# A change to a kernel

A Trainium2 kernel in Tile for eight cores. Each change is traced through the code before it is run; then its result is given, and at the end why.

## The inputs

From the reference program:

~~~python
D_MODEL = 1024
BATCH = 1
SEQ = 512
DEPTH = 1
CHUNK = 64
HEAD_DIM = 64
Q_BLOCK = 128
A_HEADS = 4
A_QK = A_HEADS * 2 * HEAD_DIM
A_WIDTH = A_HEADS * 2 * HEAD_DIM
B_HEADS = 8
B_KV_HEADS = 2
B_WINDOW_CHUNKS = 2
B_WIDTH = B_HEADS * HEAD_DIM
B_KV = B_KV_HEADS * HEAD_DIM
C_HEADS = 8
C_LEFT_CHUNKS = 8
C_WIDTH = C_HEADS * HEAD_DIM
C_MAX_REL = 256
C_REL_SIZE = C_MAX_REL + CHUNK
T5_BUCKETS = 32
T5_MAX_DIST = 128
D_FF = 2816
CONV_W = 3
N_BRANCHES = 3
EPS = 1e-6
NEG_INF = -1e30
IN_SIZES = [A_QK, A_QK, A_WIDTH, B_WIDTH, B_KV, B_KV, C_WIDTH, C_WIDTH, C_WIDTH]
IN_COLS = sum(IN_SIZES)
SPLIT_POINTS = [int(v) for v in np.cumsum(IN_SIZES)[:-1]]
kernel_name = "hybrid_gated_streaming_encoder"
_drawn_inputs = setup_float32
def setup_float32(seed: int = 0) -> dict:
    key = jax.random.key(0)
    ks = jax.random.split(key, 24)
    def nrm(k, shape, scale):
        return jax.random.normal(k, shape, jnp.float32) * scale
    return {
        'x': nrm(ks[0], (BATCH, SEQ, D_MODEL), 1.0),
        'w_in': nrm(ks[1], (DEPTH, D_MODEL, IN_COLS), D_MODEL ** -0.5),
        'lambda_q1': nrm(ks[2], (DEPTH, HEAD_DIM), 0.1),
        'lambda_k1': nrm(ks[3], (DEPTH, HEAD_DIM), 0.1),
        'lambda_q2': nrm(ks[4], (DEPTH, HEAD_DIM), 0.1),
        'lambda_k2': nrm(ks[5], (DEPTH, HEAD_DIM), 0.1),
        'subln_g': 1.0 + nrm(ks[6], (DEPTH, 2 * HEAD_DIM), 0.02),
        't5_table': nrm(ks[7], (T5_BUCKETS, A_HEADS + B_HEADS), 0.5),
        'sinks': nrm(ks[8], (DEPTH, B_HEADS), 0.5),
        'c_rel_table': nrm(ks[9], (DEPTH, C_REL_SIZE, C_HEADS), 0.5),
        'w_proj_a': nrm(ks[10], (DEPTH, A_WIDTH, D_MODEL), A_WIDTH ** -0.5),
        'w_proj_b': nrm(ks[11], (DEPTH, B_WIDTH, D_MODEL), B_WIDTH ** -0.5),
        'w_proj_c': nrm(ks[12], (DEPTH, C_WIDTH, D_MODEL), C_WIDTH ** -0.5),
        'w_gate': nrm(ks[13], (DEPTH, D_MODEL, N_BRANCHES * D_MODEL), D_MODEL ** -0.5),
        'b_gate': nrm(ks[14], (DEPTH, N_BRANCHES * D_MODEL), 0.1),
        'w_out': nrm(ks[15], (DEPTH, D_MODEL, D_MODEL), D_MODEL ** -0.5),
        'g_pre_mix': 1.0 + nrm(ks[16], (DEPTH, D_MODEL), 0.02),
        'g_post_mix': 1.0 + nrm(ks[17], (DEPTH, D_MODEL), 0.02),
        'g_pre_ffn': 1.0 + nrm(ks[18], (DEPTH, D_MODEL), 0.02),
        'g_post_ffn': 1.0 + nrm(ks[19], (DEPTH, D_MODEL), 0.02),
        'w_ffn_up': nrm(ks[20], (DEPTH, D_MODEL, 2 * D_FF), D_MODEL ** -0.5),
        'conv_w': nrm(ks[21], (DEPTH, CONV_W, 2 * D_FF), CONV_W ** -0.5),
        'conv_b': nrm(ks[22], (DEPTH, 2 * D_FF), 0.02),
        'w_ffn_down': nrm(ks[23], (DEPTH, D_FF, D_MODEL), D_FF ** -0.5),
    }
def setup_float32(seed=0):
    import zlib
    import numpy as np
    out = dict(_drawn_inputs(seed))
    spreads = {}
    factors = {'subln_g': 3.289,
     'sinks': 64.0,
     'g_post_mix': 3.477,
     'g_pre_ffn': 3.493,
     'g_post_ffn': 17.39,
     'conv_b': 3.564}
    for name, (base, spread) in spreads.items():
        noise = np.random.default_rng([zlib.crc32(name.encode()), seed]).standard_normal(out[name].shape)
        drawn = base * np.exp(spread * noise) if base else spread * noise
        out[name] = __import__('jax').numpy.asarray(drawn.astype(out[name].dtype))
    for name, factor in factors.items():
        out[name] = (out[name] * factor).astype(out[name].dtype)
    return out
def setup_inputs():
    return {k: jnp.asarray(v).astype(jnp.bfloat16) for k, v in setup_float32(0).items()}
~~~

## The kernel

This version passes the check below. Parts that the changes do not touch are left out, as marked.

~~~python
import numpy as np
import ml_dtypes
import concourse.bass as bass
from concourse import mybir
BF = mybir.dt.bfloat16
F32 = mybir.dt.float32
AF = mybir.ActivationFunctionType
OP = mybir.AluOpType
GROUPS = [list(range(8))]
NEG = -1e30
def input_shard_spec():
    return {"w_ffn_down": (None, ("core_a", "core_b", "hbm"), None)}
def _consts():
    ident = np.eye(128, dtype=np.float32)
    anti = ident[::-1].copy()
    p = np.arange(128)
    quarter = (p[:, None] % 32 == p[None, :] % 32).astype(np.float32) / 1024.0
    mats = np.concatenate([ident, anti, quarter], axis=1).astype(ml_dtypes.bfloat16)
    rel = np.arange(640) - 511
    n = np.abs(rel)
    large = 8 + sum((n >= b).astype(np.int64) for b in (12, 16, 23, 32, 46, 64, 91))
    bucket = np.where(rel > 0, 16, 0) + np.where(n < 8, n, large)
# ... lines 23 to 43 left out
def kernel(tc, ins, outs):
# ... lines 45 to 59 left out
    ):
        def keep(name, shape, dt=BF, tag=None):
            return kp.tile(shape, dt, name=name, tag=tag or name)
        def bank():
            return pp.tile([128, 512], F32, name="bank", tag="bank")
        def tbank():
            return pp.tile([128, 1024], BF, name="tbank", tag="bank")
        xt = [keep(f"xt{h}", [128, 2, 1024], tag=f"xd{h}") for h in range(2)]
        mats = keep("mats", [128, 384])
        ident, anti, quart_b = mats[:, 0:128], mats[:, 128:256], mats[:, 256:384]
# ... lines 70 to 76 left out
        t5 = keep("t5", [32, 9])
        btab = keep("btab", [64, 1792])
        crel = keep("crel", [64, 5, 2])
        sel = keep("sel", [128, 4, 128])
        lamr = keep("lamr", [128, 4, 64])
# ... lines 82 to 98 left out
        wd = keep("wd", [128, 3, 1024])
        def conv_loads():
            for g in range(2):
                s0 = pg * 352 + 2816 * g
                r0 = 12 * g
                for j in range(3):
                    nc.gpsimd.dma_start(
                        crows[r0 + 2 * j : r0 + 2 * j + 2, :],
                        cw[j, bass.ds(s0, 256)].rearrange("(m c) -> m c", c=128),
                    )
                nc.gpsimd.dma_start(crows[r0 + 6 : r0 + 9, 0:96], cw[:, bass.ds(s0 + 256, 96)])
                nc.gpsimd.dma_start(
                    crows[r0 + 9 : r0 + 11, :], cb[0, bass.ds(s0, 256)].rearrange("(m c) -> m c", c=128)
                )
                nc.gpsimd.dma_start(crows[r0 + 11 : r0 + 12, 0:96], cb[:, bass.ds(s0 + 256, 96)])
        def load_cols(dst, src, start, n):
            nc.sync.dma_start(dst, src[:, bass.ds(start, n)].rearrange("(k p) c -> p k c", p=128))
        def first_loads():
            nc.vector.memset(warm[:], 0.0)
            nc.vector.memset(ones[:], 1.0)
            nc.vector.memset(crows[:], 0.0)
            nc.gpsimd.memset(nhalf[:], -0.5)
            for a in range(2):
                nc.sync.dma_start(xt[0][:, a, :], x[128 * a : 128 * a + 128, :])
            nc.scalar.dma_start(grow1[:], ins["g_pre_mix"][:, :])
            nc.scalar.dma_start(mats[:], mats_d[:, :])
            nc.scalar.dma_start(
                btab[:], onehot_d[bass.ds(pa // 4, 1), :].rearrange("o (p c) -> (o p) c", p=64)
            )
            nc.gpsimd.dma_start(
                crel[:], ins["c_rel_table"][0][:, bass.ds(pg % 4 * 2, 2)].rearrange("(j p) h -> p j h", p=64)
            )
            nc.gpsimd.dma_start(t5[:], ins["t5_table"][:, bass.ds(pg % 4, 9)])
            load_cols(wq[:], w_in, base, 128)
            load_cols(wk[:], w_in, base + 512, 128)
            nc.sync.dma_start(xt[1][:], x[256:512, :].rearrange("(a p) d -> p a d", p=128))
        def qkb_loads():
            load_cols(wqkb[:, :, 0:64], w_in, ps * 64 + 1536, 64)
            load_cols(wqkb[:, :, 64:128], w_in, (ps // 4) * 64 + 2048, 64)
        def lam_loads():
            nc.gpsimd.dma_start(sel[:], sel_d[bass.ds(pg, 1), :].to_broadcast([128, 512]))
            nc.gpsimd.dma_start(sink_b[:], ins["sinks"][0:1, bass.ds(pg, 1)].to_broadcast([128, 1]))
            nc.gpsimd.dma_start(
                rows[0:3, :], ins["b_gate"][0].rearrange("(b c) -> b c", c=1024)[:, bass.ds(pg * 128, 128)]
            )
            nc.gpsimd.dma_start(rows[3:4, :], ins["subln_g"][:, :])
            for j, nm in enumerate(("lambda_q1", "lambda_k1", "lambda_q2", "lambda_k2")):
                nc.gpsimd.dma_start(lamr[:, j, :], ins[nm][0:1, :].to_broadcast([128, 64]))
        def second_loads():
            load_cols(wv[:, :, 0:128], w_in, base + 1024, 128)
            load_cols(wv[:, :, 128:192], w_in, (ps // 4) * 64 + 2176, 64)
            for b in range(3):
                load_cols(wg[:, :, b, :], w_gate, ps * 128 + 1024 * b, 128)
            for dst, nm, rowp in ((wpb, "w_proj_b", 64), (wpa, "w_proj_a", 128), (wpc, "w_proj_c", 128)):
                nc.sync.dma_start(
                    dst[:], ins[nm][0][:, bass.ds(ps * 128, 128)].rearrange("(k p) c -> p k c", p=rowp)
                )
            nc.sync.dma_start(expand[:], expand_d[:, :].rearrange("r (g p) -> r g p", g=3))
            for j, nm in enumerate(("g_post_mix", "g_pre_ffn", "g_post_ffn")):
                nc.sync.dma_start(grow_in[4 * j : 4 * j + 4, :], ins[nm][0].rearrange("(q c) -> q c", c=256))
            nc.sync.dma_start(wo[:], ins["w_out"][0].rearrange("(k p) c -> p k c", p=128))
            for h in range(2):
                xsrc = x[bass.ds(ps * 16 + 256 * h, 16), :]
                nc.sync.dma_start(
                    xn[h][:],
                    bass.AP(xsrc.tensor, xsrc.offset, [[128 * 1024, 2], [1024, 16], [1, 1024]]),
                )
            for g in range(2):
                load_cols(wu[:, :, 352 * g : 352 * g + 352], ins["w_ffn_up"][0], ps * 352 + 2816 * g, 352)
            nc.sync.dma_start(wd[:, 0:2, :], ins["w_ffn_down"][0][0:256, :].rearrange("(m p) c -> p m c", p=128))
            nc.sync.dma_start(wd[0:96, 2, :], ins["w_ffn_down"][0][256:352, :])
        grow = {nm: keep("row_" + nm, [128, 256]) for nm in ("g_post_mix", "g_pre_ffn", "g_post_ffn")}
        def expand_rows():
            for j, nm in enumerate(("g_post_mix", "g_pre_ffn", "g_post_ffn")):
                pb = bank()
                nc.tensor.matmul(pb[:, 0:256], expand[:, j, :], grow_in[:], start=True, stop=True)
                nc.scalar.activation(grow[nm][:], pb[:, 0:256], AF.Copy, scale=0.5 if j == 0 else 1.0)
# ... lines 176 to 190 left out
        hs = [[keep(f"hs{g}{m}", [128, 514]) for m in range(3)] for g in range(2)]
        def late_consts():
            nc.vector.tensor_copy(quart[:], quart_b)
            for g in range(2):
                for m in range(3):
                    nc.gpsimd.memset(hs[g][m][:, 0:2], 0.0)
        def rsqrt(dst, src, eps):
            if eps:
                nc.vector.tensor_scalar(dst, src, eps, None, OP.add)
            nc.gpsimd.tensor_tensor(dst, dst, nhalf[:, 0 : dst.shape[-1]], OP.pow)
        def run(*gens):
            live = list(gens)
            while live:
                for g in list(live):
                    try:
                        next(g)
                    except StopIteration:
                        live.remove(g)
        def warm_up(n):
            pb = bank()
            for _ in range(n):
                nc.tensor.matmul(pb[:, :], warm[:, 0:128], warm[:], start=True, stop=True)
        ut = [keep(f"ut{h}", [128, 8, 256]) for h in range(2)]
        xss = {}
        xgs = {}
        def g_bcast():
            for j in range(2):
                pb = bank()
                nc.tensor.matmul(pb[:], ones[:], grow1[:, 512 * j : 512 * j + 512], start=True, stop=True)
                nc.vector.tensor_copy(grow_b[:, 512 * j : 512 * j + 512], pb[:])
        def x_stats(h):
            ss = wp.tile([128, 2], F32, name="xss")
            for a in range(2):
                ja = wp.tile([128, 1024], BF, name="junka", tag="pt")
                nc.scalar.activation(ja[:], xt[h][:, a, :], AF.Square, scale=1.0 / 32.0, accum_out=ss[:, a : a + 1])
                nc.gpsimd.tensor_scalar(ss[:, a : a + 1], ss[:, a : a + 1], 1e-6, None, OP.add)
                nc.gpsimd.tensor_tensor(ss[:, a : a + 1], ss[:, a : a + 1], nhalf[:, 0:1], OP.pow)
            xss[h] = ss
        def x_g(h):
            xgs[h] = []
            for a in range(2):
                nc.vector.tensor_tensor(xt[h][:, a, :], xt[h][:, a, :], grow_b[:], OP.mult)
        xs_t = {}
        def x_scale(h):
            for a in range(2):
                xs = wp.tile([128, 1024], BF, name="xs")
                nc.vector.tensor_scalar(xs[:], xt[h][:, a, :], xss[h][:, a : a + 1], None, OP.mult)
                xs_t[h, a] = xs
        def prep_x(h):
            for a in range(2):
                xs = xs_t[h, a]
                tb = tbank()
                for k in range(8):
                    nc.tensor.transpose(tb[:, 128 * k : 128 * k + 128], xs[:, 128 * k : 128 * k + 128], ident)
                sl = slice(128 * a, 128 * a + 128)
                tv = tb[:].rearrange("p (k t) -> p k t", k=8)
                nc.vector.tensor_copy(ut[h][:, 0:4, sl], tv[:, 0:4, :])
                nc.scalar.copy(ut[h][:, 4:8, sl], tv[:, 4:8, :])
                yield
        m_ac = [keep(f"m_ac{m}", [128, 512], BF) for m in range(2)]
        m_b = keep("m_b", [128, 256], BF)
        gall = keep("gall", [1, 1664], tag="wd")
        hank = keep("hank", [128, 1280])
        def bias_a():
            eye = btab[:, 1024:1088]
            mm = nc.tensor.matmul
            for m in range(2):
                lo, hi = bank(), bank()
                c = lambda j: crel[:, j, m : m + 1]
                mm(lo[0:1, :], t5[:, 0:1], btab[0:32, 0:512], start=True, stop=False)
                mm(lo[0:1, 0:255], c(0), btab[:, 1088:1343], start=False, stop=False)
                for j in range(4):
                    mm(lo[0:1, 255 + 64 * j : 319 + 64 * j], c(j), eye, start=False, stop=False)
                mm(lo[0:1, 511:512], c(4), eye[:, 0:1], start=False, stop=True)
                mm(hi[0:1, 0:128], t5[:, 0:1], btab[0:32, 512:640], start=True, stop=False)
                mm(hi[0:1, 0:63], c(4), eye[:, 1:64], start=False, stop=False)
                mm(hi[0:1, 63:128], c(4), btab[:, 1343:1408], start=False, stop=True)
                if m == 0:
                    mm(hi[0:1, 128:512], t5[:, 4:5], btab[0:32, 640:1024], start=True, stop=False)
                    mm(hi[0:1, 128:512], t5[:, 8:9], btab[0:32, 1408:1792], start=False, stop=True)
                nc.vector.tensor_copy(gall[:, 640 * m : 640 * m + 512], lo[0:1, :])
                nc.scalar.copy(gall[:, 640 * m + 512 : 640 * m + 640], hi[0:1, 0:128])
                if m == 0:
                    nc.scalar.copy(gall[:, 1280:1664], hi[0:1, 128:512])
                yield
        def bias_b(ms):
            for m in ms:
                n = 512 if m < 2 else 256
                src = gall[:, 640 * m : 640 * m + 128]
                src = bass.AP(src.tensor, src.offset, [list(src.ap[0]), [1, 128], [1, n]])
                nc.sync.dma_start(hank[:, 512 * m : 512 * m + n], src)
        def bias_c(m):
            n = 512 if m < 2 else 256
            pb = bank()
            nc.tensor.matmul(pb[:, 0:n], anti, hank[:, 512 * m : 512 * m + n], start=True, stop=True)
            dst = m_ac[m] if m < 2 else m_b
            (nc.vector.tensor_copy if m == 0 else nc.scalar.copy)(dst[:], pb[:, 0:n])
            if m < 2:
                nc.vector.memset(m_ac[m][0:64, 448:512], NEG)
            else:
                nc.vector.memset(m_b[0:64, 0:64], NEG)
                nc.vector.memset(m_b[0:64, 192:256], NEG)
                nc.vector.memset(m_b[64:128, 0:128], NEG)
# ... lines 294 to 296 left out
        kb = keep("kb", [64, 512])
        v0 = keep("v0", [128, 4, 128])
        v1 = keep("v1", [128, 4, 128])
        vb = keep("vb", [128, 4, 64])
        a1 = keep("a1", [128, 128])
        gcol = keep("gcol", [128, 1], F32)
        def lam_prep():
            nc.vector.tensor_copy(sel_f[:, 0:1], sel[:, 2, 0:1])
            nc.vector.tensor_copy(sel_f[:, 1:2], sel[:, 3, 0:1])
            nc.vector.tensor_copy(sink_f[:], sink_b[:])
            dots = keep("dots", [128, 2], F32)
            junk = keep("lamjunk", [128, 64], F32)
            for j in range(2):
                nc.vector.tensor_tensor_reduce(
                    junk[:], lamr[:, 2 * j, :], lamr[:, 2 * j + 1, :], 1.0, 0.0, OP.mult, OP.add, dots[:, j : j + 1]
                )
            ee = keep("lamexp", [128, 2], F32)
            nc.scalar.activation(ee[:], dots[:], AF.Exp)
            lam = keep("lam", [128, 1], F32)
            nc.vector.tensor_tensor(lam[:], ee[:, 0:1], ee[:, 1:2], OP.subtract)
            nc.vector.tensor_scalar(lam[:], lam[:], 0.2, None, OP.add)
            nc.vector.tensor_scalar(lam[:], lam[:], is_a, is_c, OP.mult, OP.add)
            nc.vector.tensor_scalar(a1[:], sel[:, 1, :], lam[:], None, OP.mult)
        def col_prep():
            tp = tbank()
            nc.tensor.transpose(tp[:, 0:4], rows[:], ident[0:4, 0:4])
            nc.vector.tensor_copy(cols[:], tp[:, 0:4])
            nc.vector.tensor_scalar(gcol[:], cols[:, 3:4], 0.8, is_a, OP.mult, OP.mult)
            nc.vector.tensor_scalar(gcol[:], gcol[:], is_c, None, OP.add)
            nc.vector.tensor_scalar(cols[:, 0:3], cols[:, 0:3], 0.5, None, OP.mult)
        def conv_prep():
            tp = tbank()
            nc.tensor.transpose(tp[:, 0:24], crows[:], ident[0:24, 0:24])
            nc.vector.tensor_copy(ccol[:], tp[:, 0:24])
            for m in range(3):
                for j in range(3):
                    c = 2 * j + m if m < 2 else 6 + j
                    nc.gpsimd.tensor_scalar(diag[:, m, j, :], ident, ccol[:, c : c + 1], None, OP.mult)
        def in_qk(h):
            sl = slice(256 * h, 256 * h + 256)
            for wt, kind in ((wq, "q"), (wk, "k"), (wqkb, "b")):
                pb = bank()
                for k in range(8):
                    nc.tensor.matmul(pb[:, 0:256], wt[:, k, :], ut[h][:, k, :], start=k == 0, stop=k == 7)
                if kind == "q":
                    nc.scalar.activation(qt[:, sl], pb[:, 0:256], AF.Copy, scale=0.125)
                elif kind == "k":
                    nc.vector.tensor_copy(kt[:, sl], pb[:, 0:256])
                else:
                    nc.scalar.activation(qb[:, sl], pb[0:64, 0:256], AF.Copy, scale=0.125)
                    nc.vector.tensor_copy(kb[:, sl], pb[64:128, 0:256])
                yield
        def in_v(h):
            for a in range(2):
                t = 2 * h + a
                pb = bank()
                for k in range(8):
                    nc.tensor.matmul(
                        pb[:, 0:192], ut[h][:, k, 128 * a : 128 * a + 128], wv[:, k, :], start=k == 0, stop=k == 7
                    )
                nc.vector.tensor_tensor(v0[:, t, :], pb[:, 0:128], sel[:, 0, :], OP.mult)
                nc.vector.tensor_tensor(v1[:, t, :], pb[:, 0:128], a1[:], OP.mult)
                nc.scalar.copy(vb[:, t, :], pb[:, 128:192])
                yield
        ysa = [keep(f"ysa{h}", [128, 256]) for h in range(2)]
        ysb = [keep(f"ysb{h}", [64, 256]) for h in range(2)]
        att = [{}, {}]
        def spans(t):
            n = 128 * (t + 1)
            nb = 128 if t == 0 else 256
            return [(0, n), (512, n), (1024, nb)], 128 * t + 128 - nb
        def att_start(h):
            st = att[h]
            st["mx"] = wp.tile([128, 6], F32, name="mx")
            st["ng"] = wp.tile([128, 6], F32, name="ng")
            st["sm"] = wp.tile([128, 8], F32, name="sm")
            st["rc"] = wp.tile([128, 6], F32, name="rc")
            st["sp"] = [wp.tile([128, 1280], F32, name="sp") for _ in range(2)]
            st["pr"] = [wp.tile([128, 1280], BF, name="pr") for _ in range(2)]
            st["pt"] = [None, None]
        def score(h, a, m):
            st = att[h]
            t = 2 * h + a
            q0 = 128 * t
            sps, kb0 = spans(t)
            o, w = sps[m]
            sb = bank()
            if m < 2:
                r = slice(64 * m, 64 * m + 64)
                nc.tensor.matmul(sb[:, 0:w], qt[r, q0 : q0 + 128], kt[r, 0:w], start=True, stop=True)
                bias = m_ac[m][:, 512 - w : 512]
                init = -3.0e38
            else:
                nc.tensor.matmul(sb[:, 0:w], qb[:, q0 : q0 + 128], kb[:, kb0 : kb0 + w], start=True, stop=True)
                bias = m_b[:, 256 - w : 256]
                init = sink_f[:]
            c = 3 * a + m
            nc.vector.tensor_tensor_reduce(
                st["sp"][a][:, o : o + w], sb[:, 0:w], bias, 1.0, init, OP.add, OP.max, st["mx"][:, c : c + 1]
            )
            nc.vector.tensor_scalar(st["ng"][:, c : c + 1], st["mx"][:, c : c + 1], -1.0, None, OP.mult)
        def expo(h, a, m):
            st = att[h]
            sm = st["sm"]
            c = 3 * a + m
            o, w = spans(2 * h + a)[0][m]
            nc.scalar.activation(
                st["pr"][a][:, o : o + w],
                st["sp"][a][:, o : o + w],
                AF.Exp,
                bias=st["ng"][:, c : c + 1],
                accum_out=sm[:, c : c + 1],
            )
            if m == 2:
                nc.scalar.activation(sm[:, 6 + a : 7 + a], sink_f[:], AF.Exp, bias=st["ng"][:, c : c + 1])
# ... lines 412 to 419 left out
        def p_trans(h, a, m, eng):
            st = att[h]
            t = 2 * h + a
            if st["pt"][a] is None:
                st["pt"][a] = wp.tile([128, 10, 128], BF, name="pt", tag="pt")
# ... lines 425 to 433 left out
            (nc.scalar.copy if eng else nc.vector.tensor_copy)(st["pt"][a][:, 4 * m : 4 * m + n, :], src)
        def p_v(h):
            st = att[h]
            ys = wp.tile([128, 2, 128], F32, name="ys")
            yn = wp.tile([128, 2, 192], BF, name="yn")
            ss = wp.tile([128, 2], F32, name="yss")
            junk = wp.tile([128, 128], F32, name="yj")
            for a in range(2):
                t = 2 * h + a
                nk = t + 1
                nj = 1 if t == 0 else 2
                kb0 = spans(t)[1] // 128
                pt = st["pt"][a]
                rc = st["rc"]
                ob = bank()
                for m, vt in ((0, v0), (1, v1)):
                    for j in range(nk):
                        nc.tensor.matmul(
                            ob[:, 128 * m : 128 * m + 128],
                            pt[:, 4 * m + j, :],
                            vt[:, j, :],
                            start=j == 0,
                            stop=j == nk - 1,
                        )
                for j in range(nj):
                    nc.tensor.matmul(
                        ob[:, 256:320], pt[:, 8 + j, :], vb[:, kb0 + j, :], start=j == 0, stop=j == nj - 1
                    )
                nc.vector.tensor_scalar(ys[:, a, :], ob[:, 0:128], rc[:, 3 * a : 3 * a + 1], None, OP.mult)
                nc.vector.scalar_tensor_tensor(
                    ys[:, a, :], ob[:, 128:256], rc[:, 3 * a + 1 : 3 * a + 2], ys[:, a, :], OP.mult, OP.add
                )
                nc.scalar.activation(yn[:, a, 128:192], ob[:, 256:320], AF.Copy, scale=rc[:, 3 * a + 2 : 3 * a + 3])
                nc.vector.tensor_tensor_reduce(
                    junk[:], ys[:, a, :], ys[:, a, :], 1.0 / 128.0, 1e-5, OP.mult, OP.add, ss[:, a : a + 1]
                )
                yield
            rsqrt(ss[:], ss[:], None)
            st["yn"] = yn
            yield
            nc.vector.tensor_scalar(ss[:], ss[:], is_a, is_c, OP.mult, OP.add)
            for a in range(2):
                nc.vector.tensor_scalar(yn[:, a, 0:128], ys[:, a, :], ss[:, a : a + 1], None, OP.mult)
            st["yn"] = yn
        def y_out(h):
            yn = att[h]["yn"]
            tb = tbank()
            for a in range(2):
                nc.tensor.transpose(tb[0:64, 256 + 128 * a : 384 + 128 * a], yn[:, a, 128:192], ident)
            for a in range(2):
                nc.tensor.transpose(tb[:, 128 * a : 128 * a + 128], yn[:, a, 0:128], ident)
            nc.scalar.copy(ysb[h][:], tb[0:64, 256:512])
            nc.vector.tensor_scalar(ysa[h][:], tb[:, 0:256], gcol[:], None, OP.mult)
        th = [keep(f"th{h}", [128, 3, 256], F32, tag=("btab", "hank")[h]) for h in range(2)]
        def gates(h):
            for b in (1, 0, 2):
                pb = bank()
                for k in range(8):
                    nc.tensor.matmul(pb[:, 0:256], wg[:, k, b, :], ut[h][:, k, :], start=k == 0, stop=k == 7)
                nc.scalar.activation(th[h][:, b, :], pb[:, 0:256], AF.Tanh, scale=0.5, bias=cols[:, b : b + 1])
                yield
        mixs = [keep(f"mixs{h}", [128, 256]) for h in range(2)]
        def proj_mix(h):
            parts = {}
            for b, wt, rhs, nk, o in ((1, wpb, ybr, 8, 0), (0, wpa, yac, 4, 0), (2, wpc, yac, 4, 4)):
                pb = bank()
                for k in range(nk):
                    nc.tensor.matmul(pb[:, 0:256], wt[:, k, :], rhs[h][:, o + k, :], start=k == 0, stop=k == nk - 1)
                pm = wp.tile([128, 256], F32, name=f"pm{b}")
                nc.vector.scalar_tensor_tensor(pm[:], th[h][:, b, :], 1.0, pb[:, 0:256], OP.add, OP.mult)
                parts[b] = pm
                if b == 0:
                    nc.gpsimd.tensor_tensor(parts[1][:], parts[0][:], parts[1][:], OP.add)
                yield
            nat = lambda ap: ap.rearrange("p (a s i) -> p a s i", a=2, s=8)
            nc.vector.tensor_tensor(
                mixs[h][:].rearrange("p (s a i) -> p a s i", a=2, s=8), nat(parts[1][:]), nat(parts[2][:]), OP.add
            )
# ... lines 512 to 515 left out
        def res_stats(h):
            pb = bank()
            for q in range(4):
                nc.tensor.matmul(
                    pb[32 * q : 32 * q + 32, 0:256],
                    ident[0:32, 0:32],
                    xn[h][:, 256 * q : 256 * q + 256],
                    start=True,
                    stop=True,
                    tile_position=(0, 32 * q),
                )
            nc.vector.tensor_copy(xr[h][:], pb[:, 0:256])
            junk = wp.tile([128, 256], BF, name="qj")
            nc.scalar.activation(junk[:], xr[h][:], AF.Square, accum_out=stat[h][:, 3:4])
            nc.gpsimd.tensor_tensor(xrg[h][:], xr[h][:], grow["g_pre_ffn"][:], OP.mult)
        def out_norm(h):
            zb = bank()
            for r in range(8):
                for q in range(4):
                    nc.tensor.matmul(
                        zb[32 * q : 32 * q + 32, 0:256],
                        mixr[h][:, r, :],
                        wo[:, r, 256 * q : 256 * q + 256],
                        start=r == 0,
                        stop=r == 7,
                        tile_position=(0, 32 * q),
                    )
            st = stat[h]
            j0 = wp.tile([128, 256], BF, name="qj")
            zg = wp.tile([128, 256], F32, name="zg")
            nc.vector.tensor_tensor(zg[:], zb[:, 0:256], grow["g_post_mix"][:], OP.mult)
            nc.scalar.activation(j0[:], zb[:, 0:256], AF.Square, scale=0.5, accum_out=st[:, 0:1])
            j1 = wp.tile([128, 256], BF, name="qk")
            nc.scalar.activation(j1[:], zg[:], AF.Square, accum_out=st[:, 1:2])
            j2 = wp.tile([128, 256], BF, name="ql")
            nc.vector.tensor_tensor_reduce(j2[:], zg[:], xr[h][:], 2.0, 0.0, OP.mult, OP.add, st[:, 2:3])
            zgg = wp.tile([128, 256], F32, name="zgg")
            nc.vector.tensor_tensor(zgg[:], zg[:], grow["g_pre_ffn"][:], OP.mult)
            yield
            pb = bank()
            nc.tensor.matmul(pb[:, 0:4], quart[:], st[:], start=True, stop=True)
            sm = wp.tile([128, 4], F32, name="osm")
            nc.vector.tensor_scalar(sm[:], pb[:, 0:4], 1e-6, None, OP.add)
            rs = wp.tile([128, 2], F32, name="ors")
            nc.gpsimd.tensor_tensor(rs[:, 0:1], sm[:, 0:1], nhalf[:, 0:1], OP.pow)
            t1 = wp.tile([128, 1], F32, name="ot")
            nc.vector.tensor_scalar(t1[:], pb[:, 1:2], rs[:, 0:1], pb[:, 2:3], OP.mult, OP.add)
            nc.vector.tensor_scalar(t1[:], t1[:], rs[:, 0:1], sm[:, 3:4], OP.mult, OP.add)
            nc.gpsimd.tensor_tensor(rs[:, 1:2], t1[:], nhalf[:, 0:1], OP.pow)
            nc.vector.scalar_tensor_tensor(zgg[:], zgg[:], rs[:, 0:1], xrg[h][:], OP.mult, OP.add)
            u = wp.tile([128, 256], BF, name="u2")
            nc.vector.tensor_scalar(u[:], zgg[:], rs[:, 1:2], None, OP.mult)
            nc.vector.scalar_tensor_tensor(hres[h][:], zg[:], rs[:, 0:1], xr[h][:], OP.mult, OP.add)
            yield
            tb = tbank()
            for j in range(2):
                nc.tensor.transpose(tb[:, 128 * j : 128 * j + 128], u[:, 128 * j : 128 * j + 128], ident)
            nc.vector.tensor_copy(
                u2s[h][:].rearrange("p (q j t) -> p j q t", q=4, j=2),
                tb[:, 0:256].rearrange("p (j q t) -> p j q t", j=2, q=4),
            )
        act = [[keep(f"act{h}{m}", [128, 256]) for m in range(3)] for h in range(2)]
        msz = (128, 128, 96)
        def ffn_up(h):
            rhs = u2r[h][:].rearrange("p r (k a i) -> p k a r i", k=8, a=2)
            c0 = 256 * h
            for m in range(3):
                n = msz[m]
                for g in range(2):
                    pb = bank()
                    o = 352 * g + 128 * m
                    for k in range(8):
                        nc.tensor.matmul(
                            pb[0:n, 0:256].rearrange("p (a r i) -> p a r i", a=2, r=8),
                            wu[:, k, o : o + n],
                            rhs[:, k],
                            start=k == 0,
                            stop=k == 7,
                        )
                    r0 = 12 * g
                    if m < 2:
                        tap = [ccol[0:n, r0 + 2 * j + m : r0 + 2 * j + m + 1] for j in range(3)]
                        bia = ccol[0:n, r0 + 9 + m : r0 + 10 + m]
                    else:
                        tap = [ccol[0:n, r0 + 6 + j : r0 + 7 + j] for j in range(3)]
                        bia = ccol[0:n, r0 + 11 : r0 + 12]
                    hh = hs[g][m]
                    nc.scalar.copy(hh[0:n, c0 + 2 : c0 + 258], pb[0:n, 0:256])
                    if g == 0:
                        gbia = bia
                    else:
                        acc = wp.tile([128, 256], F32, name="cv1")
                        nc.scalar.activation(acc[0:n, :], pb[0:n, 0:256], AF.Identity, scale=tap[2], bias=bia)
                        for j in (1, 0):
                            nc.vector.scalar_tensor_tensor(
                                acc[0:n, :], hh[0:n, c0 + j : c0 + j + 256], tap[j], acc[0:n, :], OP.mult, OP.add
                            )
                    yield
                pb = bank()
                for j in range(3):
                    nc.tensor.matmul(
                        pb[0:n, 0:256],
                        diag[0:n, m, j, 0:n],
                        hs[0][m][0:n, c0 + j : c0 + j + 256],
                        start=j == 0,
                        stop=j == 2,
                    )
                ge = wp.tile([128, 256], F32, name="ge")
                nc.scalar.activation(ge[0:n, :], pb[0:n, 0:256], AF.Gelu_apprx_tanh, bias=gbia)
                nc.vector.tensor_tensor(act[h][m][0:n, :], ge[0:n, :], acc[0:n, :], OP.mult)
                yield
        dns = [None, None]
        def ffn_down(h):
            dns[h] = keep(f"dns{h}", [128, 4, 2, 256], tag=f"xd{h}")
            for a in range(2):
                for c in range(2):
                    pb = bank()
                    for m in range(3):
                        nc.tensor.matmul(
                            pb[:, :],
                            act[h][m][0 : msz[m], 128 * a : 128 * a + 128],
                            wd[0 : msz[m], m, 512 * c : 512 * c + 512],
                            start=m == 0,
                            stop=m == 2,
                        )
                    dst = dns[h][:, 2 * c : 2 * c + 2, a, :]
                    src = pb[:].rearrange("p (q f) -> p q f", q=2)
                    if c == 0:
                        nc.vector.tensor_copy(dst, src)
                    else:
                        nc.scalar.copy(dst, src)
                yield
        ofin = [keep(f"ofin{h}", [128, 256]) for h in range(2)]
        def final(h):
            zb = bank()
            for r in range(8):
                nc.tensor.matmul(zb[:, 0:256], ident, dnr[h][:, r, :], start=r == 0, stop=r == 7)
            junk = wp.tile([128, 256], BF, name="qj")
            ss = wp.tile([128, 1], F32, name="fss")
            nc.scalar.activation(junk[:], zb[:, 0:256], AF.Square, accum_out=ss[:])
            zg = wp.tile([128, 256], F32, name="zg")
            nc.vector.tensor_tensor(zg[:], zb[:, 0:256], grow["g_post_ffn"][:], OP.mult)
            pb = bank()
            nc.tensor.matmul(pb[:, 0:1], quart[:], ss[:], start=True, stop=True)
            rs = wp.tile([128, 1], F32, name="frs")
            nc.vector.tensor_scalar(rs[:], pb[:, 0:1], 1e-6, None, OP.add)
            nc.gpsimd.tensor_tensor(rs[:], rs[:], nhalf[:, 0:1], OP.pow)
            nc.vector.scalar_tensor_tensor(ofin[h][:], zg[:], rs[:], hres[h][:], OP.mult, OP.add)
        def store(h):
            for a in range(2):
                r0 = 256 * h + 128 * a
                (nc.sync, nc.scalar)[a].dma_start(
                    out[r0 : r0 + 128, :].rearrange("p (q c) -> p q c", q=4),
                    fin[h][:].rearrange("p (q a) c -> p q a c", a=2)[:, :, a, :],
                )
        with (
            tc.collective(replica_groups=GROUPS, shared_outs=shared, sems=12) as cc,
            tc.manual_schedule(),
        ):
            sems = list(cc.sems)
            def send(dst, src, **how):
                s = sems.pop(0)
                inc = cc.remote_dma_broadcast_einops(dst, src, remote_sem=s, **how)
                cc.wait_inc(s, inc, acquire=[dst])
            def send_y(h):
                send(ybr[h][:], ysb[h][:], repeat="R p f -> S p R f")
                send(yac[h][:], ysa[h][:], repeat="R p f -> S p R f")
            def send_mix(h):
                send(mixr[h][:], mixs[h][:], rearrange="R p (S f) -> S p R f")
            def send_u2(h):
                send(u2r[h][:], u2s[h][:], repeat="R p f -> S p R f")
            def send_dn(h):
                send(
                    dnr[h][:],
                    dns[h][:].rearrange("p q a c -> p (q a) c"),
                    rearrange="R (S i) b c -> S (b i) R c",
                )
            def send_fin(h):
                send(fin[h][:], ofin[h][:], repeat="R (b i) c -> S (R i) b c", sizes={"b": 8})
            first_loads()
            warm_up(7)
            g_bcast()
            warm_up(5)
            x_stats(0)
            x_g(0)
            x_scale(0)
            qkb_loads()
            ba = bias_a()
            px = prep_x(0)
            next(ba)
            bias_b((0,))
            next(px)
            next(ba)
            bias_b((1, 2))
            next(px)
            warm_up(3)
            lam_loads()
            second_loads()
            qk = in_qk(0)
            next(qk)
            x_g(1)
            x_stats(1)
            conv_loads()
            next(qk)
            lam_prep()
            x_scale(1)
            run(qk)
            warm_up(3)
            for m in range(3):
                bias_c(m)
            att_start(0)
            px = prep_x(1)
            score(0, 0, 0)
            score(0, 0, 1)
            expo(0, 0, 0)
            next(px)
            score(0, 1, 0)
            score(0, 1, 1)
            expo(0, 0, 1)
            next(px)
            expo(0, 1, 0)
            score(0, 0, 2)
            score(0, 1, 2)
            expo(0, 1, 1)
            col_prep()
            warm_up(4)
            expo(0, 0, 2)
            expo(0, 1, 2)
            v = in_v(0)
            p_trans(0, 0, 0, 0)
            p_trans(0, 0, 1, 1)
            next(v)
            p_trans(0, 1, 0, 0)
            p_trans(0, 1, 1, 1)
            run(v)
            p_trans(0, 0, 2, 0)
            p_trans(0, 1, 2, 1)
            recips(0)
            qk = in_qk(1)
            next(qk)
            pv = p_v(0)
            next(pv)
            next(pv)
            next(qk)
            run(qk)
            late_consts()
            att_start(1)
            g0 = gates(0)
            next(g0)
            score(1, 0, 0)
            next(pv)
            score(1, 0, 1)
            run(pv)
            score(1, 0, 2)
            expo(1, 0, 0)
            next(g0)
            expo(1, 0, 1)
            expo(1, 0, 2)
            y_out(0)
            send_y(0)
            v = in_v(1)
            next(v)
            score(1, 1, 0)
            score(1, 1, 1)
            score(1, 1, 2)
            run(v)
            run(g0)
            expo(1, 1, 0)
            expo(1, 1, 1)
            expo(1, 1, 2)
            for m in range(3):
                p_trans(1, 0, m, m % 2)
            pm0 = proj_mix(0)
            next(pm0)
            next(pm0)
            for m in range(3):
                p_trans(1, 1, m, m % 2)
            recips(1)
            run(pm0)
            send_mix(0)
            pv = p_v(1)
            next(pv)
            next(pv)
            g1 = gates(1)
            next(g1)
            run(pv)
            next(g1)
            y_out(1)
            send_y(1)
            run(g1)
            expand_rows()
            conv_prep()
            res_stats(0)
            on0 = out_norm(0)
            next(on0)
            res_stats(1)
            pm1 = proj_mix(1)
            next(pm1)
            next(on0)
            next(pm1)
            next(pm1)
            run(on0)
            send_u2(0)
            run(pm1)
            send_mix(1)
            warm_up(6)
            on1 = out_norm(1)
            next(on1)
            up0 = ffn_up(0)
            next(up0)
            next(up0)
            next(on1)
            next(up0)
            next(up0)
            run(on1)
            send_u2(1)
            run(up0)
            run(ffn_down(0))
            send_dn(0)
            up1 = ffn_up(1)
            for _ in range(7):
                next(up1)
            final(0)
            send_fin(0)
            store(0)
            run(up1)
            run(ffn_down(1))
            send_dn(1)
            warm_up(8)
            final(1)
            send_fin(1)
            store(1)
~~~

## The check

Each version is built for the chip and then run in the instruction-level simulator with its race detector on. The run must end, and the outputs must be finite and agree with the reference within bounds. A version can fail by a data race, a semaphore race, a deadlock, NaN or inf, wrong values, a read of memory that it has not written, or a refusal by the build. The simulator fills memory that was never written with NaN and refuses most reads of bytes that still belong to an earlier tile. Tile gives a tile its slot at its first write; tiles of one tag take their slots in the order in which the code first writes them, while other ready work may be reordered; a deadlock over slots is found when the kernel is built.

## Change 1, to the kernel above

~~~diff
--- before.py
+++ after.py
@@ -135,15 +135,16 @@
         def qkb_loads():
             load_cols(wqkb[:, :, 0:64], w_in, ps * 64 + 1536, 64)
             load_cols(wqkb[:, :, 64:128], w_in, (ps // 4) * 64 + 2048, 64)
-        def lam_loads():
+        def sel_loads():
             nc.gpsimd.dma_start(sel[:], sel_d[bass.ds(pg, 1), :].to_broadcast([128, 512]))
             nc.gpsimd.dma_start(sink_b[:], ins["sinks"][0:1, bass.ds(pg, 1)].to_broadcast([128, 1]))
+        def lam_loads():
+            for j, nm in enumerate(("lambda_q1", "lambda_k1", "lambda_q2", "lambda_k2")):
+                nc.gpsimd.dma_start(lamr[:, j, :], ins[nm][0:1, :].to_broadcast([128, 64]))
             nc.gpsimd.dma_start(
                 rows[0:3, :], ins["b_gate"][0].rearrange("(b c) -> b c", c=1024)[:, bass.ds(pg * 128, 128)]
             )
             nc.gpsimd.dma_start(rows[3:4, :], ins["subln_g"][:, :])
-            for j, nm in enumerate(("lambda_q1", "lambda_k1", "lambda_q2", "lambda_k2")):
-                nc.gpsimd.dma_start(lamr[:, j, :], ins[nm][0:1, :].to_broadcast([128, 64]))
         def second_loads():
             load_cols(wv[:, :, 0:128], w_in, base + 1024, 128)
             load_cols(wv[:, :, 128:192], w_in, (ps // 4) * 64 + 2176, 64)
@@ -239,44 +240,45 @@
         def prep_x(h):
             for a in range(2):
                 xs = xs_t[h, a]
-                tb = tbank()
-                for k in range(8):
-                    nc.tensor.transpose(tb[:, 128 * k : 128 * k + 128], xs[:, 128 * k : 128 * k + 128], ident)
                 sl = slice(128 * a, 128 * a + 128)
-                tv = tb[:].rearrange("p (k t) -> p k t", k=8)
-                nc.vector.tensor_copy(ut[h][:, 0:4, sl], tv[:, 0:4, :])
-                nc.scalar.copy(ut[h][:, 4:8, sl], tv[:, 4:8, :])
+                for g in range(2):
+                    tb = tbank()
+                    for k in range(4):
+                        nc.tensor.transpose(
+                            tb[:, 128 * k : 128 * k + 128], xs[:, 512 * g + 128 * k : 512 * g + 128 * k + 128], ident
+                        )
+                    dst = ut[h][:, 4 * g : 4 * g + 4, sl]
+                    src = tb[:, 0:512].rearrange("p (k t) -> p k t", k=4)
+                    (nc.scalar.copy if g == 0 else nc.vector.tensor_copy)(dst, src)
                 yield
         m_ac = [keep(f"m_ac{m}", [128, 512], BF) for m in range(2)]
         m_b = keep("m_b", [128, 256], BF)
-        gall = keep("gall", [1, 1664], tag="wd")
+        gall = keep("gall", [2, 640], tag="wd")
+        gall_b = keep("gall_b", [1, 384])
         hank = keep("hank", [128, 1280])
         def bias_a():
             eye = btab[:, 1024:1088]
             mm = nc.tensor.matmul
-            for m in range(2):
-                lo, hi = bank(), bank()
-                c = lambda j: crel[:, j, m : m + 1]
-                mm(lo[0:1, :], t5[:, 0:1], btab[0:32, 0:512], start=True, stop=False)
-                mm(lo[0:1, 0:255], c(0), btab[:, 1088:1343], start=False, stop=False)
-                for j in range(4):
-                    mm(lo[0:1, 255 + 64 * j : 319 + 64 * j], c(j), eye, start=False, stop=False)
-                mm(lo[0:1, 511:512], c(4), eye[:, 0:1], start=False, stop=True)
-                mm(hi[0:1, 0:128], t5[:, 0:1], btab[0:32, 512:640], start=True, stop=False)
-                mm(hi[0:1, 0:63], c(4), eye[:, 1:64], start=False, stop=False)
-                mm(hi[0:1, 63:128], c(4), btab[:, 1343:1408], start=False, stop=True)
-                if m == 0:
-                    mm(hi[0:1, 128:512], t5[:, 4:5], btab[0:32, 640:1024], start=True, stop=False)
-                    mm(hi[0:1, 128:512], t5[:, 8:9], btab[0:32, 1408:1792], start=False, stop=True)
-                nc.vector.tensor_copy(gall[:, 640 * m : 640 * m + 512], lo[0:1, :])
-                nc.scalar.copy(gall[:, 640 * m + 512 : 640 * m + 640], hi[0:1, 0:128])
-                if m == 0:
-                    nc.scalar.copy(gall[:, 1280:1664], hi[0:1, 128:512])
-                yield
-        def bias_b(ms):
-            for m in ms:
+            lo, hi, hb = bank(), bank(), bank()
+            c = lambda j: crel[:, j, :]
+            ta = t5[:, 0:1].to_broadcast([32, 2])
+            mm(lo[0:2, :], ta, btab[0:32, 0:512], start=True, stop=False)
+            mm(lo[0:2, 0:255], c(0), btab[:, 1088:1343], start=False, stop=False)
+            for j in range(4):
+                mm(lo[0:2, 255 + 64 * j : 319 + 64 * j], c(j), eye, start=False, stop=False)
+            mm(lo[0:2, 511:512], c(4), eye[:, 0:1], start=False, stop=True)
+            mm(hi[0:2, 0:128], ta, btab[0:32, 512:640], start=True, stop=False)
+            mm(hi[0:2, 0:63], c(4), eye[:, 1:64], start=False, stop=False)
+            mm(hi[0:2, 63:128], c(4), btab[:, 1343:1408], start=False, stop=True)
+            mm(hb[0:1, 0:384], t5[:, 4:5], btab[0:32, 640:1024], start=True, stop=False)
+            mm(hb[0:1, 0:384], t5[:, 8:9], btab[0:32, 1408:1792], start=False, stop=True)
+            nc.scalar.copy(gall[:, 512:640], hi[0:2, 0:128])
+            nc.vector.tensor_copy(gall[:, 0:512], lo[0:2, :])
+            nc.scalar.copy(gall_b[:], hb[0:1, 0:384])
+        def bias_b():
+            for m in range(3):
                 n = 512 if m < 2 else 256
-                src = gall[:, 640 * m : 640 * m + 128]
+                src = gall[m : m + 1, 0:128] if m < 2 else gall_b[:, 0:128]
                 src = bass.AP(src.tensor, src.offset, [list(src.ap[0]), [1, 128], [1, n]])
                 nc.sync.dma_start(hank[:, 512 * m : 512 * m + n], src)
         def bias_c(m):
@@ -300,10 +302,11 @@
         vb = keep("vb", [128, 4, 64])
         a1 = keep("a1", [128, 128])
         gcol = keep("gcol", [128, 1], F32)
-        def lam_prep():
+        def sel_prep():
             nc.vector.tensor_copy(sel_f[:, 0:1], sel[:, 2, 0:1])
             nc.vector.tensor_copy(sel_f[:, 1:2], sel[:, 3, 0:1])
             nc.vector.tensor_copy(sink_f[:], sink_b[:])
+        def lam_prep():
             dots = keep("dots", [128, 2], F32)
             junk = keep("lamjunk", [128, 64], F32)
             for j in range(2):
@@ -328,6 +331,7 @@
             tp = tbank()
             nc.tensor.transpose(tp[:, 0:24], crows[:], ident[0:24, 0:24])
             nc.vector.tensor_copy(ccol[:], tp[:, 0:24])
+        def diag_prep():
             for m in range(3):
                 for j in range(3):
                     c = 2 * j + m if m < 2 else 6 + j
@@ -356,7 +360,7 @@
                     )
                 nc.vector.tensor_tensor(v0[:, t, :], pb[:, 0:128], sel[:, 0, :], OP.mult)
                 nc.vector.tensor_tensor(v1[:, t, :], pb[:, 0:128], a1[:], OP.mult)
-                nc.scalar.copy(vb[:, t, :], pb[:, 128:192])
+                nc.vector.tensor_copy(vb[:, t, :], pb[:, 128:192])
                 yield
         ysa = [keep(f"ysa{h}", [128, 256]) for h in range(2)]
         ysb = [keep(f"ysb{h}", [64, 256]) for h in range(2)]
@@ -455,15 +459,16 @@
                             start=j == 0,
                             stop=j == nk - 1,
                         )
+                ob2 = bank()
                 for j in range(nj):
                     nc.tensor.matmul(
-                        ob[:, 256:320], pt[:, 8 + j, :], vb[:, kb0 + j, :], start=j == 0, stop=j == nj - 1
+                        ob2[:, 0:64], pt[:, 8 + j, :], vb[:, kb0 + j, :], start=j == 0, stop=j == nj - 1
                     )
                 nc.vector.tensor_scalar(ys[:, a, :], ob[:, 0:128], rc[:, 3 * a : 3 * a + 1], None, OP.mult)
                 nc.vector.scalar_tensor_tensor(
                     ys[:, a, :], ob[:, 128:256], rc[:, 3 * a + 1 : 3 * a + 2], ys[:, a, :], OP.mult, OP.add
                 )
-                nc.scalar.activation(yn[:, a, 128:192], ob[:, 256:320], AF.Copy, scale=rc[:, 3 * a + 2 : 3 * a + 3])
+                nc.scalar.activation(yn[:, a, 128:192], ob2[:, 0:64], AF.Copy, scale=rc[:, 3 * a + 2 : 3 * a + 3])
                 nc.vector.tensor_tensor_reduce(
                     junk[:], ys[:, a, :], ys[:, a, :], 1.0 / 128.0, 1e-5, OP.mult, OP.add, ss[:, a : a + 1]
                 )
@@ -479,10 +484,11 @@
             yn = att[h]["yn"]
             tb = tbank()
             for a in range(2):
-                nc.tensor.transpose(tb[0:64, 256 + 128 * a : 384 + 128 * a], yn[:, a, 128:192], ident)
+                nc.tensor.transpose(tb[0:64, 128 * a : 128 * a + 128], yn[:, a, 128:192], ident)
+            nc.scalar.copy(ysb[h][:], tb[0:64, 0:256])
+            tb = tbank()
             for a in range(2):
                 nc.tensor.transpose(tb[:, 128 * a : 128 * a + 128], yn[:, a, 0:128], ident)
-            nc.scalar.copy(ysb[h][:], tb[0:64, 256:512])
             nc.vector.tensor_scalar(ysa[h][:], tb[:, 0:256], gcol[:], None, OP.mult)
         th = [keep(f"th{h}", [128, 3, 256], F32, tag=("btab", "hank")[h]) for h in range(2)]
         def gates(h):
@@ -581,7 +587,7 @@
             c0 = 256 * h
             for m in range(3):
                 n = msz[m]
-                for g in range(2):
+                for g in (1, 0):
                     pb = bank()
                     o = 352 * g + 128 * m
                     for k in range(8):
@@ -664,7 +670,7 @@
         def store(h):
             for a in range(2):
                 r0 = 256 * h + 128 * a
-                (nc.sync, nc.scalar)[a].dma_start(
+                nc.sync.dma_start(
                     out[r0 : r0 + 128, :].rearrange("p (q c) -> p q c", q=4),
                     fin[h][:].rearrange("p (q a) c -> p q a c", a=2)[:, :, a, :],
                 )
@@ -695,32 +701,28 @@
             first_loads()
             warm_up(7)
             g_bcast()
-            warm_up(5)
+            warm_up(6)
             x_stats(0)
             x_g(0)
             x_scale(0)
+            sel_loads()
             qkb_loads()
-            ba = bias_a()
             px = prep_x(0)
-            next(ba)
-            bias_b((0,))
             next(px)
-            next(ba)
-            bias_b((1, 2))
             next(px)
-            warm_up(3)
-            lam_loads()
+            bias_a()
+            bias_b()
             second_loads()
             qk = in_qk(0)
-            next(qk)
             x_g(1)
             x_stats(1)
+            lam_loads()
             conv_loads()
             next(qk)
-            lam_prep()
+            next(qk)
+            sel_prep()
             x_scale(1)
             run(qk)
-            warm_up(3)
             for m in range(3):
                 bias_c(m)
             att_start(0)
@@ -737,7 +739,7 @@
             score(0, 0, 2)
             score(0, 1, 2)
             expo(0, 1, 1)
-            col_prep()
+            lam_prep()
             warm_up(4)
             expo(0, 0, 2)
             expo(0, 1, 2)
@@ -757,32 +759,33 @@
             next(pv)
             next(pv)
             next(qk)
+            next(pv)
+            late_consts()
+            col_prep()
             run(qk)
-            late_consts()
+            run(pv)
             att_start(1)
             g0 = gates(0)
+            y_out(0)
+            send_y(0)
+            score(1, 0, 0)
+            score(1, 0, 1)
+            score(1, 0, 2)
             next(g0)
-            score(1, 0, 0)
-            next(pv)
-            score(1, 0, 1)
-            run(pv)
-            score(1, 0, 2)
             expo(1, 0, 0)
-            next(g0)
             expo(1, 0, 1)
             expo(1, 0, 2)
-            y_out(0)
-            send_y(0)
-            v = in_v(1)
-            next(v)
             score(1, 1, 0)
             score(1, 1, 1)
             score(1, 1, 2)
-            run(v)
-            run(g0)
+            next(g0)
             expo(1, 1, 0)
             expo(1, 1, 1)
             expo(1, 1, 2)
+            run(in_v(1))
+            run(g0)
+            conv_prep()
+            diag_prep()
             for m in range(3):
                 p_trans(1, 0, m, m % 2)
             pm0 = proj_mix(0)
@@ -804,14 +807,13 @@
             send_y(1)
             run(g1)
             expand_rows()
-            conv_prep()
             res_stats(0)
             on0 = out_norm(0)
             next(on0)
             res_stats(1)
             pm1 = proj_mix(1)
+            next(on0)
             next(pm1)
-            next(on0)
             next(pm1)
             next(pm1)
             run(on0)
@@ -822,14 +824,14 @@
             on1 = out_norm(1)
             next(on1)
             up0 = ffn_up(0)
+            next(on1)
             next(up0)
-            next(up0)
-            next(on1)
             next(up0)
             next(up0)
             run(on1)
             send_u2(1)
             run(up0)
+            warm_up(4)
             run(ffn_down(0))
             send_dn(0)
             up1 = ffn_up(1)
@@ -839,6 +841,7 @@
             send_fin(0)
             store(0)
             run(up1)
+            warm_up(4)
             run(ffn_down(1))
             send_dn(1)
             warm_up(8)
~~~

### Trace

1. Hunks in order.
 - `lam_loads` splits: `sel_loads` takes `sel`, `sink_b`; `lam_loads` keeps `lamr`, `rows`.
 - `prep_x`: one 8-transpose bank becomes two 4-transpose banks; `ut[h]`.
 - `bias_a`/`bias_b`: `gall` [1,1664] becomes [2,640] (tag "wd"), new `gall_b` [1,384], banks `lo, hi, hb`; plain functions, no longer generators.
 - `lam_prep` splits off `sel_prep` (`sel_f`, `sink_f`); `conv_prep` splits off `diag_prep`.
 - `in_v`: `vb` copy moves to Vector. `p_v`: `ob2` bank added. `y_out`: two banks.
 - `ffn_up`: `for g in (1, 0)`. `store`: both DMAs on Sync.
 - Main order: loads, bias, `lam_prep`, `col_prep`, `p_v(0)`, `y_out(0)`, `in_v(1)`, `conv_prep`, `out_norm`, `ffn_up` and warm-ups move.

2. `sel`, `sink_b`, `lamr`, `rows`. `sel_loads()` precedes `sel_prep()`, which writes `sel_f` and `sink_f`. First uses of `sink_f`: `score(0, 0, 2)`, after `sel_prep`. `is_a`/`is_c` are named in left-out lines; their printed uses are in `lam_prep`, `col_prep` and the tail of `p_v`, all later than `sel_prep`. Does `a1` exist before its reader? `lam_prep()` stands before `v = in_v(0)`, and the read `a1[:]` is inside `next(v)`. `lam_loads()` stands before `conv_loads()`, well ahead of `lam_prep`. Every producer precedes its reader in the code.

3. `prep_x`. g=0, k=0: columns 0:128 of `xs` go to `tb[:, 0:128]`, then to `ut[:, 0]`. g=0, k=3: 384:512 to `ut[:, 3]`. g=1, k=0: 512:640 to `ut[:, 4]`. g=1, k=3: 896:1024 to `ut[:, 7]`. The view `tb[:, 0:512]` as (4,128) matches `dst` [128,4,128]. Reads touch only the 512 written columns. Two-byte transposes here have unit step and even runs, so the pairwise write rule of the Trainium skill's PSUM page leaves each element in place. Two generator steps are still taken for each half, so all of `ut` is filled before `in_qk`.

4. `bias_a` arithmetic. Formerly for m = 0 and 1 the T5 term was the same `t5[:, 0:1]` and the relative term was `crel[:, j, m]`. Now the stationary operand `ta` is the column repeated, giving two equal output rows, and `c(j)` = `crel[:, j, :]` is [64,2], giving row m its own column. K is 32 with `btab[0:32]` and 64 with `btab[:]`, both starting at partition 0. `lo` pieces: 0:255, then 255:319, 319:383, 383:447, 447:511, then 511:512; all 512 columns get T5 plus one relative term. `hi`: 0:63 and 63:128 over 0:128. `hb`: 384 columns from `btab` 640:1024 plus 1408:1792, as before.
 Accumulation: `lo` opens with start over all 512 columns, `hi` over 128, `hb` over 384; each is in its own bank, so no start clears another open group. The former second start inside `hi` is gone.
 Is the stationary operand legal? `t5[:, 0:1].to_broadcast([32, 2])` has partition step one row and a free step 0. Dim 0 is intact; the repetition is an element step along the partition, and this is a read. The fast weight load range (-1,023 to 1,024) includes 0 and needs 128 weights anyway. The Trainium skill states no bar to a zero step here; a builder refusal remains a small unproved possibility, not something the lines show.

5. `gall` and the Hankel read. `scalar.copy(gall[:, 512:640], hi[0:2, 0:128])` and `tensor_copy(gall[:, 0:512], lo[0:2, :])` start at partition 0 on both sides. All 640 columns of both rows are written. `bias_b`, m=0: offset 0, elements i+j up to 127+511 = 638 < 640. m=1: `gall[1:2, 0:128]` starts at row 1; dim 0 is `src.ap[0]` with count 1, later dims have steps of 1 inside that row, last element again 638. m=2: `gall_b`, 127+255 = 382 < 384. So no run leaves its row, which is the DMA page's condition for SBUF-side patterns. A DMA may start at partition 1. The destinations 0:512, 512:1024, 1024:1280 of `hank` match `bias_c`.
 Slot "wd": `gall` is first written in `bias_a`, read in `bias_b`, and `wd` is first written by `second_loads()` afterwards. Sync waits for two Hankel DMAs on the same queue, which depend only on earlier loads and PE work; no cycle. `gall_b` has its own tag, growth 768 bytes a partition; the total cannot be formed.

6. Banks. How many are open at once? `bias_a` takes three, first written lo, hi, hb, and each is read right afterwards without needing another bank. `p_v` holds `ob` and `ob2`; both readers follow in the same step. The bank count is unseen, but `bank()` tiles were already held two at a time and no reader waits on a later bank. Three slots suffice; how many the pool has cannot be read here. In `y_out` the first `tb` is read by `nc.scalar.copy(ysb[h][:], tb[0:64, 0:256])`, with columns 0:256 written by the two 64-row transposes.

7. `p_v(0)` and `col_prep`. `p_v` yields three times. First two `next(pv)`, then a third performs `rsqrt`; `run(pv)` scales `yn[:, a, 0:128]`. Only then comes `y_out(0)`. `col_prep()` writes `cols` and `gcol` before `y_out(0)` reads `gcol` and before `next(g0)` reads `cols`. `in_qk(1)` takes two `next` and one `run`: all three kinds done before `score(1, ...)`. `in_qk(0)`: two `next`, then `run`, the same three.
 `in_v(1)` now follows all h=1 scores; `v0`, `v1`, `vb` for t=2,3 are read only in `p_v(1)`, later. `p_v(0)` reads t=0,1, from `in_v(0)`.

8. `conv_prep`/`diag_prep` moved ahead of `gates(1)` and `proj_mix(0)`. Both are called, `ccol` first. Could `diag` share a tag with a weight still read by `gates(1)`? Its declaration is in left-out lines, so nothing is claimed. `crows` was loaded in `conv_loads()`. `ident` is never overwritten in the printed code.

9. `ffn_up` order. m=0: g=1 writes `hs[1][0]`, `acc`, taps from r0=12; g=0 writes `hs[0][0]` and sets `gbia` from r0=0. After the loop the diag matmuls read `hs[0][m]`, then Gelu uses `gbia`, then `ge * acc`. Does a name go unset or stale? `gbia` and `acc` are both assigned per m before use; `n`, `hh` do not leak into the later lines except `n`, equal for both g. For `up1`, seven `next` leave m=2 after g=1; `final(0)` uses other tile names, so it asks for no slot of `acc`'s tag. h=1 reads columns 256:258 from h=0's copies, complete after `run(up0)`.

10. Sends. Order stays y0 (2), mix0, y1 (2), u2_0, mix1, u2_1, dn0, fin0, dn1, fin1: 12 of 12 semaphores, identical on every core. Could an earlier wait block a send? `next(on0)` now precedes the first `next(pm1)`; that step needs only PE, Vector and Pool work on data from mix0, sent long before. `next(on1)` before `next(up0)` likewise depends on mix1 only. `send_y(0)` is earlier, but its destinations are `ybr[0]`, `yac[0]`, first read in `proj_mix(0)`; their declarations are left out.

11. `store`: Sync already waited on `fin[h]` for a=0; the second DMA adds disjoint rows. Added warm-ups write fresh banks from `warm`, which the last `warm_up(8)` also reads, so it lives to the end.

12. Weighing. No printed line shows a reader ahead of its writer, an overlap of starts in a bank, or a changed value. The riskiest new access is the row-1 read `gall[1:2, 0:128]` widened to 512; it closes on 638 < 640 and on the two-row copies. Residual doubts are the zero-step stationary operand and unseen tags. The forecast is a pass.

Verdict before the run: it passes the check (chance of passing: 84 in 100).

### Result

The version passed the check.

## Why change 1 passed

A near version read memory that it had not written, or went out of bounds:

~~~text
concourse.bass_interp.WorkerFailure: Worker process crashed during simulation: 1 (exit code 1), 2 (exit code 1), 3 (exit code 1), 4 (exit code 1), 5 (exit code 1), 6 (exit code 1), 7 (exit code 1), 8 (exit code 1)
Worker 1 raised RuntimeError: Attempt to read data for sbuf tensor sink_f_157 (id: 54) accessed memory that's uninitialized
(The other workers' errors are in this exception's `raised`, and on stderr.)
~~~

From that version to this one:

~~~diff
--- before.py
+++ after.py
@@ -303,8 +303,9 @@
         a1 = keep("a1", [128, 128])
         gcol = keep("gcol", [128, 1], F32)
-        def lam_prep():
+        def sel_prep():
             nc.vector.tensor_copy(sel_f[:, 0:1], sel[:, 2, 0:1])
             nc.vector.tensor_copy(sel_f[:, 1:2], sel[:, 3, 0:1])
             nc.vector.tensor_copy(sink_f[:], sink_b[:])
+        def lam_prep():
             dots = keep("dots", [128, 2], F32)
             junk = keep("lamjunk", [128, 64], F32)
@@ -720,4 +721,5 @@
             next(qk)
             next(qk)
+            sel_prep()
             x_scale(1)
             run(qk)
~~~

The easiest place to break was the split of `lam_prep`. In this version `lam_prep()` runs only after `expo(0, 1, 1)`, while `score(0, 0, 2)` and `score(0, 1, 2)` run before it and take `init = sink_f[:]`. Had the copy `nc.vector.tensor_copy(sink_f[:], sink_b[:])` stayed inside `lam_prep`, those two scores would read `sink_f` before any write.

The added `sel_prep()`, placed after the second `next(qk)` and before `x_scale(1)`, makes that copy ahead of every `score`; `sel_loads()` has issued the load of `sink_b` earlier still.

The near version shows what this prevents. It lacks `sel_prep`: the three copies stand in `lam_prep`, and nothing else printed writes `sink_f`. Its run stopped with "sbuf tensor sink_f_157 (id: 54) accessed memory that's uninitialized". The message names the tensor but not the reading instruction; the reader is likely `score(0, 0, 2)`, the first printed use. The rule, that a read of memory that the version has not written can fail it, comes from the check and the message; that `sink_f` is read ahead of its write there is taken from the order of the code.

In the kernel before change 1, `lam_prep()` ran before `x_scale(1)`, so the same copy was early enough. In this version `sel_f` is written in the same `sel_prep()`; `is_a` and `is_c`, taken here to be its columns since their lines are left out, are first used later, in `lam_prep`.

On a chip. No chip run of this version is shown, and a pass in the simulator leaves that open.

The trace in hindsight. The forecast was right. Step 2 decided it: it put `sel_prep` before `score(0, 0, 2)`, the first use of `sink_f`, which is exactly the order the near version broke. Step 12 nevertheless named the row-1 read of `gall` as the riskiest access; that place was sound but is not where the near version failed.

Step 10 is false in "`next(on1)` before `next(up0)` likewise depends on mix1 only": `next(on1)` before `next(up0)` is the second step of `out_norm(1)`, which also reads `xrg[1]` and `xr[1]` from `res_stats(1)`; both are written earlier, so the conclusion stands. Its "on data from mix0" for `next(on0)` is false in the same way: that step also reads `xrg[0]` and `xr[0]` from `res_stats(0)`, again written earlier.

Step 5 is false in "which depend only on earlier loads and PE work": the Hankel DMAs read `gall`, so they also depend on the Scalar and Vector copies into it; still no cycle follows. Step 1 is false in calling both bias functions "no longer generators": only `bias_a` had been one, and `bias_b` was a plain function before.

The pass settles for the build and simulator the zero-step operand `ta`, and that the pool's banks suffice, which step 6 left open; it does not give their number. Steps 6, 8 and 10 rested partly on left-out declarations.

To carry over. When a preparation function is moved later, list each tile it writes and find the first reader of each in the new main order; a tile read before the new place needs its write ahead of that reader, for example split off and left early, as `sink_f`'s is here.
